# A change to a kernel

A Trainium2 kernel in Tile. Each change is traced through the code before it is run; then its result is given, and at the end why.

## The inputs

From the reference program:

~~~python
D_MODEL = 2048
BATCH = 1
SEQ = 512
DEPTH = 1
N_META = 16
CHUNK = 64
BLOCK = 128
PAD = BLOCK - N_META
CONV_W = 4
EPS = 1e-6
NEG = -1e30
DN_HEADS = 6
DN_DK = 128
DN_DV = 128
GLA_HEADS = 5
GLA_DK = 64
GLA_DV = 128
GLA_RANK = 16
GLA_NORMALIZER = 16.0
FOX_HEADS = 5
FOX_D = 128
DN_W = DN_HEADS * DN_DV
DN_KW = DN_HEADS * DN_DK
GLA_KW = GLA_HEADS * GLA_DK
GLA_W = GLA_HEADS * GLA_DV
FOX_W = FOX_HEADS * FOX_D
MIX_W = DN_W + GLA_W + FOX_W
DN_CONV_CH = 2 * DN_KW + DN_W
COL_SIZES = (DN_KW, DN_KW, DN_W, DN_W, DN_HEADS, DN_HEADS,
             GLA_KW, GLA_KW, GLA_W, GLA_W, GLA_RANK,
             FOX_W, FOX_W, FOX_W, FOX_W, FOX_HEADS)
IN_COLS = sum(COL_SIZES)
kernel_name = 'hymba_style_deltanet_gla_fox_hybrid'
_drawn_inputs = setup_inputs
def setup_inputs(seed: int = 0) -> dict:
    key = jax.random.key(seed)
    ks = jax.random.split(key, 16)
    f32 = jnp.float32
    x = jax.random.normal(ks[0], (BATCH, SEQ, D_MODEL), f32)
    meta_tokens = jax.random.normal(ks[1], (N_META, D_MODEL), f32)
    norm_w = 1.0 + 0.02 * jax.random.normal(ks[2], (DEPTH, D_MODEL), f32)
    w_in = jax.random.normal(ks[3], (DEPTH, D_MODEL, IN_COLS), f32) * D_MODEL ** -0.5
    conv_w = jax.random.normal(ks[4], (DEPTH, CONV_W, DN_CONV_CH), f32) * CONV_W ** -0.5
    a_log = jnp.log(jax.random.uniform(ks[5], (DEPTH, DN_HEADS), f32, 1.0, 16.0))
    dt = jnp.exp(jax.random.uniform(ks[6], (DEPTH, DN_HEADS), f32, math.log(1e-3), math.log(1e-1)))
    dt_bias = dt + jnp.log(-jnp.expm1(-dt))
    dn_norm_w = 1.0 + 0.02 * jax.random.normal(ks[7], (DEPTH, DN_DV), f32)
    w_gk2 = jax.random.normal(ks[8], (DEPTH, GLA_RANK, GLA_KW), f32) * GLA_RANK ** -0.5
    b_gk = 0.1 * jax.random.normal(ks[9], (DEPTH, GLA_KW), f32)
    gla_norm_w = 1.0 + 0.02 * jax.random.normal(ks[10], (DEPTH, GLA_DV), f32)
    b_f = 2.0 + 0.5 * jax.random.normal(ks[11], (DEPTH, FOX_HEADS), f32)
    w_out = jax.random.normal(ks[12], (DEPTH, MIX_W, D_MODEL), f32) * (MIX_W ** -0.5) * (2 * DEPTH) ** -0.5
    final_norm_w = 1.0 + 0.02 * jax.random.normal(ks[13], (D_MODEL,), f32)
    return {'x': x, 'meta_tokens': meta_tokens, 'norm_w': norm_w, 'w_in': w_in, 'conv_w': conv_w,
            'a_log': a_log, 'dt_bias': dt_bias, 'dn_norm_w': dn_norm_w, 'w_gk2': w_gk2,
            'b_gk': b_gk, 'gla_norm_w': gla_norm_w, 'b_f': b_f, 'w_out': w_out,
            'final_norm_w': final_norm_w}
def setup_inputs(seed=0):
    import zlib
    import numpy as np
    out = dict(_drawn_inputs(seed))
    spreads = {}
    factors = {'norm_w': 4.449,
     'a_log': 4.117,
     'dn_norm_w': 8.0,
     'b_gk': 5.891,
     'gla_norm_w': 8.0,
     'b_f': 4.113,
     'final_norm_w': 2.774}
    for name, (base, spread) in spreads.items():
        noise = np.random.default_rng([zlib.crc32(name.encode()), seed]).standard_normal(out[name].shape)
        drawn = base * np.exp(spread * noise) if base else spread * noise
        out[name] = jnp.asarray(drawn.astype(out[name].dtype))
    for name, factor in factors.items():
        out[name] = (out[name] * factor).astype(out[name].dtype)
    return out
~~~

## The kernel

This version passes the check below. Parts that the changes do not touch are left out, as marked.

~~~python
from contextlib import ExitStack
import concourse.bass as bass
import concourse.tile as tile
from concourse import mybir
from concourse._compat import with_exitstack
from concourse.masks import make_identity
F32 = mybir.dt.float32
F32R = mybir.dt.float32r
I32 = mybir.dt.int32
U8 = mybir.dt.uint8
BF16 = mybir.dt.bfloat16
AF = mybir.ActivationFunctionType
ALU = mybir.AluOpType
PSUM = bass.MemoryType.PSUM
DRAM = bass.MemoryType.DRAM
P = 128
D = 2048
KT = D // P
NM = 16
S = 512
T = NM + S
HT = T // 2
NB = S // P
EPS = 1e-6
H = 3
NN = NB * H
BIG = 1e30
LOW = -87.0
DN_HEADS, GLA_HEADS, FOX_HEADS = 6, 5, 5
SH = 8
NK = 8
H1 = 1
SKIP = 0
G1 = 5
R0 = 32
R1 = R0 + 17
def _cols():
    def run(start, n):
        return list(range(start, start + n))
# ... lines 40 to 42 left out
    def add(key, cols):
        name[key] = len(blocks)
        blocks.append(cols)
    for g in range(2):
        for h in range(H * g, H * g + H):
# ... lines 48 to 53 left out
    for p in range(3):
# ... lines 55 to 59 left out
        for h in range(2 * p, min(2 * p + 2, GLA_HEADS)):
            add(("gv", h), run(3724 + P * h, P))
    for h in range(FOX_HEADS):
        for what, start in (("fk", 5660), ("fv", 6300), ("fq", 5020), ("fz", 6940)):
            add((what, h), run(start + P * h, P))
    return gates, [c for b in blocks for c in b], name
GATE_COLS, COLS, BLOCK_OF = _cols()
NBLK = len(COLS) // P
@with_exitstack
def tile_hybrid_trunk(ctx, tc, xT, xtok, mtok, w_gate, w_in, w_out, w_dn, consts, lmask, fin_w, out, dbg=None):
# ... lines 70 to 72 left out
    pool = lambda n, b, **kw: ctx.enter_context(tc.tile_pool(name=n, bufs=b, **kw))
    cst = pool("cst", 1)
    hp = pool("hp", 2 * KT)
    wp = pool("wp", 2)
    six = pool("six", 14)
    wk = pool("wk", 2)
    psb = pool("psb", 4, space=PSUM)
    psm = pool("psm", 4, space=PSUM)
    drp = pool("drp", 1, space=DRAM)
    def row(name, dt=F32):
        return wk.tile([P, 3 + T], dt, tag="row", bufs=7, name=name)
    def t15(name, shape=(P, H, P), dt=F32):
        return wk.tile(list(shape), dt, tag="t15", bufs=6, name=name)
    V, A, G, PE = nc.vector, nc.scalar, nc.gpsimd, nc.tensor
    A.preload_act_table_set("natural_log_exp_and_others")
    def dump(name, ap):
        if name in dbg:
            nc.sync.dma_start(out=dbg[name], in_=ap)
    ident = cst.tile([P, P], F32, name="ident")
# ... lines 92 to 94 left out
    eps_c = cst.tile([P, 1], F32, name="eps_c")
    G.memset(eps_c, EPS)
    half_c = cst.tile([P, 2], F32, name="half_c")
# ... lines 98 to 100 left out
    zero_c = cst.tile([P, 1], F32, name="zero_c")
    G.memset(zero_c, 0.0)
    cpk = cst.tile([P, 101], F32, name="cpk")
# ... lines 104 to 106 left out
    spare_c = cst.tile([P, HT], F32, name="spare_c")
# ... lines 108 to 111 left out
    lmk = cst.tile([P, 6, 32], U8, name="lmk")
    dnws = cst.tile([P, 1], F32, name="dnws")
    def more_constants():
        lm32 = wk.tile([P, 6, 32], I32, tag="t15", bufs=6, name="lm32")
        nc.sync.dma_start(out=cpk[:, 16:], in_=consts[:, 16:101])
        nc.sync.dma_start(out=lm32, in_=lmask)
        V.tensor_copy(lmk, lm32)
        V.tensor_scalar_mul(dnws, dnw, float(P) ** -0.5)
    raws = []
    def load_half(src, name, raw=None):
        if raw is None:
            raw = wp.tile([P, 1024], F32, tag="raw", name=f"raw{name}")
        nc.sync.dma_start(out=raw, in_=src)
        hi = wp.tile([P, 1024], F32R, tag="hi", name=f"whi{name}")
        lo = wp.tile([P, 1024], F32R, tag="lo", name=f"wlo{name}")
        split(raw, hi, lo)
        due[0] += rate[0]
        while due[0] > 0 and chores:
            cost = next(chores[0], None)
            if cost is None:
                chores.pop(0)
            else:
                due[0] -= cost
        return hi, lo
    chores, rate, due = [], [1], [0]
    def split(raw, hi, lo):
        with tc.high_priority(offset=1000000):
            pace[0] = A.copy(hi, raw).ins
            pace[1] = V.tensor_tensor(out=lo, in0=raw, in1=hi.bitcast(F32), op=ALU.subtract).ins
            splits.append(pace[1])
            heads_.append(pace[0])
    pace, splits, heads_, waits = [None, None], [], [], []
    def paced(*ins):
        for x in ins:
            tc.add_manual_dep(x.ins, pace[x.ins.engine == pace[1].engine].name, mybir.DependencyInfo(
                mybir.DependencyClass.NoSync, mybir.DependencyReason.DATA), reason="paced")
    def raw_rows(src, name):
        raw = row(f"raw{name}")[:, : src.shape[-1]]
        nc.sync.dma_start(out=raw, in_=src)
        return raw, name
    def split_rows(raw, name):
        n = raw.shape[-1]
        both = six.tile([P, 2, 512], F32R, tag="six", name=f"w{name}")
        hi, lo = both[:, 0, :n], both[:, 1, :n]
        split(raw, hi, lo)
        return hi, lo
    def part(name, n=512):
        return hp.tile([P, T], F32R, tag="x", name=name)[:, :n]
    order, later, sooner = [], [], []
    PLACE = {
        "pss00": (('gv', 3), 66),
# ... lines 163 to 166 left out
        "pss05": (('gk', 2), 22),
        "pss06": (('gk', 2), 32),
        "pg00": (('gk', 2), 60),
        "pfx00": (('pair', 2), 52),
        "pfx01": (('pair', 2), 90),
        "pfx02": (('pair', 2), 128),
        "pfx03": (('pair', 2), 166),
        "pfx10": (('pair', 3), 86),
        "pfx11": (('pair', 3), 124),
        "pfx12": (('pair', 3), 162),
        "pfx13": (('pair', 3), 200),
        "pfx20": (('pair', 4), 121),
        "pfx21": (('pair', 4), 159),
        "pfx22": (('pair', 4), 197),
        "pfx23": (('pair', 4), 235),
        "pfx30": (('pair', 6), 68),
        "pfx31": (('pair', 6), 106),
        "pfx32": (('pair', 6), 144),
        "pfx33": (('pair', 6), 182),
        "pfx40": (('pa', 0), 46),
        "pfx41": (('pa', 0), 76),
        "pfx42": (('pa', 0), 100),
        "pfx43": (('pa', 0), 124),
        "pss22": (('pair', 1), 4),
        "pss23": (('pair', 1), 20),
        "pss24": (('pair', 1), 36),
        "pss25": (('pair', 1), 52),
        "pss26": (('pair', 1), 68),
        "pg02": (('pair', 1), 90),
        "pss10": (('fk', 0), 84),
        "pss11": (('fk', 0), 90),
        "pss12": (('fv', 0), 16),
# ... lines 199 to 204 left out
    def behind(mm, n):
        later.append((mm.ins, len(order) + n))
    head = {}
    def place(tile, mm, first=True, last=False):
        if tile in PLACE:
            key, n = PLACE[tile]
            if first:
                later.append((mm.ins, (key, n)))
            if last:
                sooner.append((mm.ins, (key, n + 4)))
            if last or not tile.startswith("pfx"):
                PLACE.pop(tile)
    xh, xl = [], []
    rstd = cst.tile([P, T], F32, name="rstd")
    def inproj_part(ps, parts, k0, n, hi, lo, m=P):
        for j in range(n):
            k = k0 + j
            for wt, xx in ((hi, xh), (hi, xl), (lo, xh)):
                for p_, (t0, nt) in zip(ps, parts):
                    mm = PE.matmul(p_[:, :nt], wt[:, j * m : (j + 1) * m], xx[k][:, t0 : t0 + nt],
                                   start=(k == 0 and wt is hi and xx is xh),
                                   stop=(k == KT - 1 and wt is lo))
                    order.append(mm.ins)
    def inproj_begin(key, meta=True, first=0):
        b = BLOCK_OF[key]
        n = (T - first) // 2
        parts = [(first, n), (first + n, n)] if meta else [(NM, S)]
        ps = [psb.tile([P, 512], F32, tag="b", name=f"pp{b}_{i}") for i in range(len(parts))]
        return b, ps, parts
    done = {}
    def inproj(key, meta=True, first=0):
        if key not in done:
            b, ps, parts = inproj_begin(key, meta, first)
            head[key] = len(order)
            for half in range(2):
                inproj_part(ps, parts, 8 * half, 8, *load_half(w_in[b, half], f"{b}_{half}"))
            done[key] = [(p_[:, :n], t0, n) for p_, (t0, n) in zip(ps, parts)]
        return done.pop(key)
    NF = 4
    def first_quarter(i, q):
        return raw_rows(w_in[BLOCK_OF["dz", i], q // 2][:, (q % 2) * 512 : (q % 2 + 1) * 512], f"{i}q{q}")
    xs = {}
    def fetch_x(c):
        xs[c] = six.tile([P, 2, T], F32, tag="six", name=f"xs{c}")
        if c > 0:
            nc.sync.dma_start(out=xs[c], in_=xT[:, 2 * c : 2 * c + 2, :])
    firsts = []
    def fetch_first():
        fetch_x(0)
        for j in range(2):
            nc.sync.dma_start(out=xs[0][:, j], in_=xT[:, j])
            firsts.append(first_quarter(j, 0))
        firsts.extend(first_quarter(i, 0) for i in (2, 3))
        fetch_x(1)
    def load_x(c):
# ... lines 260 to 262 left out
        for j in range(2):
            k = 2 * c + j
            if c == 0 and j == 1:
                wq.append(split_rows(*firsts[0]))
            xh.append(part(f"xh{k}", T))
            xl.append(part(f"xl{k}", T))
            A.activation(xh[k], t[:, j], AF.Copy, scale=nwc[:, k : k + 1])
            V.scalar_tensor_tensor(out=xl[k], in0=t[:, j], scalar=nwc[:, k : k + 1],
                                   in1=xh[k].bitcast(F32), op0=ALU.mult, op1=ALU.subtract)
    pw = psm.tile([P, 512], F32, tag="m", name="warm")
    for i in range(10):
        PE.matmul(pw[:, :P], ones, ones, start=True, stop=True)
    def first_part(ps, q, hi, lo, j):
        k = 4 * q + j
        for wt, xx in ((hi, xh), (hi, xl), (lo, xh)):
            mm = PE.matmul(ps[:, :S], wt[:, j * P : (j + 1) * P], xx[k][:, NM:T],
                      start=(k == 0 and wt is hi and xx is xh), stop=(k == KT - 1 and wt is lo))
        return mm
    fetch_first()
    begun = [inproj_begin(("dz", h), False)[1:] for h in range(NF)]
    for q in range(4):
        wq = []
        load_x(2 * q)
        for i in range(NF):
            if q + i > 0:
                wq.append(split_rows(*(first_quarter(i, q) if q else firsts[i])))
            if i == 1 and q or i == NF - 1 and not q:
                load_x(2 * q + 1)
        for j in range(4):
# ... lines 292 to 301 left out
    ssq = wk.tile([P, 5, 2], F32, tag="ssq", bufs=1, name="ssq")
    rsc = wk.tile([P, 5], F32, tag="rsc", bufs=1, name="rsc")
    G.memset(ssq, 1.0)
    for b in range(5):
        r = NM if b == 4 else P
        for c in range(2):
            t = wp.tile([P, 1024], F32, tag=("raw", "hi", "lo")[(2 * b + c) % 3], name=f"xt{b}{c}")
            src = mtok if b == 4 else xtok[b * P : (b + 1) * P]
            nc.sync.dma_start(out=t[:r], in_=src[:, c * 1024 : (c + 1) * 1024])
            A.activation(t[:r], t[:r], AF.Square, accum_out=ssq[:r, b, c : c + 1])
    V.tensor_tensor(out=rsc, in0=ssq[:, :, 0], in1=ssq[:, :, 1], op=ALU.add)
    A.activation(rsc, rsc, AF.Ln, scale=1.0 / D, bias=eps_c)
    A.activation(rsc, rsc, AF.Exp, scale=-0.5)
    pr = [psm.tile([P, 512], F32, tag="m", name=f"pr{a}") for a in range(2)]
# ... lines 316 to 323 left out
    wgr = wp.tile([P, 1024], F32, tag="raw", name="rawgate")
    nc.sync.dma_start(out=wgr, in_=w_gate)
    wg = []
    for i, tag in enumerate(("hi", "lo")):
        w3 = wp.tile([P, 8, P], F32R, tag=tag, name=f"wg{i}")
        r3 = wgr[:, 512 * i : 512 * i + 512].rearrange("p (k c) -> p k c", c=64)
        A.copy(w3[:, :, 0:64], r3)
        V.tensor_tensor(out=w3[:, :, 64:], in0=r3, in1=w3[:, :, 0:64].bitcast(F32), op=ALU.subtract)
        wg.append(w3)
    def evac(parts, dst, off=0, rows=slice(0, P), scale=None):
        for p_, t0, n in parts:
            o = dst[rows, off + t0 : off + t0 + n]
            if scale is None:
                V.tensor_tensor(out=o, in0=p_[rows], in1=rstd[rows, t0 : t0 + n], op=ALU.mult)
            else:
                V.scalar_tensor_tensor(out=o, in0=p_[rows], scalar=scale, in1=rstd[rows, t0 : t0 + n],
                                       op0=ALU.mult, op1=ALU.mult)
    maxes = []
    def silu(dst, src, name):
        n = src.shape[-1]
        t = row(f"st{name}")[:, :T]
        t = t[:, :n]
        maxes.append(G.tensor_scalar_max(t, src, LOW).ins)
        A.activation(t, t, AF.Exp, scale=-1.0)
        A.activation(t, t, AF.Ln, bias=1.0)
        A.activation(t, t, AF.Exp, scale=-1.0)
        V.tensor_tensor(out=dst, in0=src, in1=t, op=ALU.mult)
    zs, triples = {}, {}
    def z_slot(kind, h):
        if (kind, h // 3) not in triples:
            triples[kind, h // 3] = six.tile([P, 3, T], F32, tag="six", name=f"zs{kind}{h // 3}")
        return triples[kind, h // 3][:, h % 3, :S]
    def gate_z(kind, h, t=None):
        parts = inproj((kind, h), meta=False)
        p_, t0, n = parts[0]
        z = row(f"z{kind}{h}")[:, :T]
        V.tensor_tensor(out=z[:, :S], in0=p_, in1=rstd[:, t0 : t0 + n], op=ALU.mult)
        if t is None:
            t = z_slot(kind, h) if kind == "dz" else z[:, :S]
        silu(t, z[:, :S], f"{kind}{h}")
        zs[kind, h] = t
        if kind == "gz":
            if h >= G1:
                r = row(f"zg{h}")[:, :S]
                nc.sync.dma_start(out=r, in_=zd[DN_HEADS + h])
                V.tensor_tensor(out=t, in0=t, in1=r, op=ALU.mult)
            nc.sync.dma_start(out=zd[DN_HEADS + h], in_=t)
        if kind == "fz":
            nc.sync.dma_start(out=zd[DN_HEADS + GLA_HEADS + h], in_=t)
# ... lines 373 to 375 left out
    pgate = [psm.tile([P, 512], F32, tag="m", name=f"pgate{a}") for a in range(2)]
    for k in range(KT):
        for xx in (xh, xl):
            for a in range(2):
                PE.matmul(pgate[a][:, :HT], wg[k // 8][:, k % 8, :], xx[k][:, a * HT : (a + 1) * HT],
                          start=(k == 0 and xx is xh), stop=(k == KT - 1 and xx is xl))
    for a in range(2):
        h_ = slice(a * HT, (a + 1) * HT)
        g2 = t15(f"g2{a}", (64, HT))
        A.copy(g2, pgate[a][64:, :HT])
        V.tensor_tensor(out=g2, in0=pgate[a][:64, :HT], in1=g2, op=ALU.add)
        V.tensor_tensor(out=misc[:, h_], in0=g2, in1=rstd[:64, h_], op=ALU.mult)
    gcn = six.tile([48, T + 320], F32R, tag="six", name="gcn")
    glr, wgk = gcn[:, :T], gcn[:, T:]
    raw = row("rawgk")[:48, :320]
# ... lines 391 to 394 left out
    V.scalar_tensor_tensor(out=wgk, in0=whi.bitcast(F32), scalar=mcc[:48, 7:8], in1=raw, op0=ALU.mult, op1=ALU.add)
    A.copy(glr[0:32], misc[0:32])
    V.tensor_tensor(out=glr[32:48], in0=misc[0:16], in1=glr[0:16].bitcast(F32), op=ALU.subtract)
    gr = slice(R0, R1)
    gw = six.tile([P, 3, T], F32, tag="six", name="gw")
    scm, gt, ga = gw[:, 0], gw[:, 1], gw[:, 2]
    gd = drp.tile([17, T], F32, name="gd")
    gcol = cst.tile([P, 5, 17], F32, name="gcol")
    def gates():
        esc = cst.tile([P, 1], F32, name="esc")
        A.activation(esc[gr], mcc[gr, 2:3], AF.Exp)
        V.tensor_scalar(gt[gr], misc[gr], mcc[gr, 0:1], mcc[gr, 1:2], ALU.add, ALU.mult)
        V.scalar_tensor_tensor(out=ga[gr], in0=gt[gr], scalar=-1.0, in1=gt[gr], op0=ALU.mult, op1=ALU.min)
        A.activation(ga[gr], ga[gr], AF.Exp)
        A.activation(ga[gr], ga[gr], AF.Ln, bias=1.0)
        V.scalar_tensor_tensor(out=gt[gr], in0=gt[gr], scalar=0.0, in1=ga[gr], op0=ALU.min, op1=ALU.subtract)
# ... lines 411 to 414 left out
        pt = psm.tile([P, 512], F32, tag="m", name="ptg")
# ... lines 416 to 422 left out
    KC = NK * P
    PAIRS = [(h, *b) for h in range(H1, FOX_HEADS) for b in (("fk", "fq"), ("fv", "fz"))][SKIP:]
    ti = drp.tile([len(PAIRS), 4, P, KC], F32, name="ti")
    tw = drp.tile([SH // 2, 4, P, 1024], F32, name="tw")
    zd = drp.tile([DN_HEADS + GLA_HEADS + FOX_HEADS - 1, P, S], F32, name="zd")
    ready = 0
    def steps_of(jobs):
        nonlocal ready
        for kind, out_, in_ in jobs:
            if kind:
                paced(G.dma_start(out=out_, in_=in_, accum_op=ALU.add, max_dma_last_dim=2048))
            else:
                x = G.dma_start(out=out_, in_=in_)
                paced(x)
                if ready < 4:
                    ready += 1
                    tc.add_manual_dep(x.ins, maxes[0].name, mybir.DependencyInfo(
                        mybir.DependencyClass.NoSync, mybir.DependencyReason.DATA), reason="behind")
            yield 1.6 if kind else 1
    def in_jobs(n):
        h, one, two = PAIRS[n]
        w = lambda key, half: w_in[BLOCK_OF[key, h], half][:, :KC]
        o = [ti[n, i] for i in range(4)]
        return [[(0, o[0], w(two, 0)), (0, o[2], w(one, 0)), (0, o[1], w(one, 0)), (0, o[3], w(one, 1))],
                [(1, o[0], w(two, 1)), (1, o[2], w(two, 0))], [(1, o[1], o[0])], [(1, o[3], o[1])]]
    def out_jobs(j):
        w = lambda i, J: w_dn[J, 2 * j + i]
        o = [tw[j, i] for i in range(4)]
        return [[(0, o[0], w(0, 1)), (0, o[2], w(1, 1)), (0, o[1], w(1, 1)), (0, o[3], w(1, 0))],
                [(1, o[0], w(0, 0)), (1, o[2], w(0, 1))], [(1, o[1], o[0])], [(1, o[3], o[1])]]
    def jobs(*groups):
        for st in range(4):
            for g_ in groups:
                chores.append(steps_of(g_[st]))
    xt_ = {}
    def x_sums(ks):
        three = {}
        for k in ks:
            three[k] = six.tile([P, 3, T], F32R, tag="six", name=f"t_{k}")
# ... lines 462 to 476 left out
    def x_last():
        for k in range(NK):
            r = row(f"xe{k}")[:, :T]
            nc.gpsimd.dma_start(out=r.rearrange("p (i t) -> p i t", i=2), in_=xT[:, k : k + 9 : 8, HT:])
            x12, x22 = r[:, :HT], r[:, HT:]
            A.activation(x12, x12, AF.Copy, scale=nwc[:, k : k + 1])
            x = V.scalar_tensor_tensor(out=x22, in0=x22, scalar=nwc[:, k + 8 : k + 9], in1=x12, op0=ALU.mult,
                                       op1=ALU.subtract)
            A.copy(xh[k][:, HT:], x22)
            x = V.tensor_tensor(out=xl[k][:, HT:], in0=x22, in1=xh[k][:, HT:].bitcast(F32), op=ALU.subtract)
        tc.add_manual_dep(kqs[0], x.ins.name, mybir.DependencyInfo(
            mybir.DependencyClass.NoSync, mybir.DependencyReason.DATA), reason="behind")
    third = [0]
    def inproj_pair(n, c1, c2, tmp, each=None):
        h, one, two = PAIRS[n]
        b1, b2 = BLOCK_OF[one, h], BLOCK_OF[two, h]
        ta, tb = tmp[:, :HT], tmp[:, HT:]
        bank = lambda i: psb.tile([P, 512], F32, tag="b", name=f"pp{b1}_{i}")
        lo_, hi_, dead = slice(0, HT), slice(HT, T), slice(NM, HT)
        def product(p_, src, xx, first=False, cols=slice(0, HT)):
            third[0] += 1
            hi, lo = load_half(src, f"{b1}_{len(order)}", raws[0] if third[0] % 3 == 0 and 1 < n and h < FOX_HEADS - 1 else None)
            todo = [(hi, j, i) for j in range(NK) for i in range(2)] + [(lo, j, 0) for j in range(NK)]
            for i, (wt, j, part_) in enumerate(todo):
                m = PE.matmul(p_[:, cols], wt[:, j * P : (j + 1) * P], xx[j][part_][:, cols],
                              start=first and i == 0, stop=i == len(todo) - 1, skip_group_check=True)
                if i == 0 and n + len(order) > head["pair", n]:
                    later.append((m.ins, len(order) - (1 if len(order) == head["pair", n] else NK + 1)))
                order.append(m.ins)
            if each:
                each((len(order) - head["pair", n]) // (3 * NK) - 1)
        head["pair", n] = len(order)
        xs_ = lambda ks, sl: [(xh[k][:, sl], xl[k][:, sl]) for k in ks]
        sums = lambda nm: [xt_[nm, k] for k in range(NK)]
        up, dn = range(NK), range(8, 8 + NK)
        a, b = bank("a"), bank("b")
        product(a, w_in[b1, 0], xs_(up, lo_), True)
        A.copy(ta, a[:, :HT])
        product(b, w_in[b1, 1], xs_(dn, lo_), True)
        V.tensor_tensor(out=c1[:, lo_], in0=b[:, :HT], in1=ta, op=ALU.add)
        product(a, ti[n, 1], sums("t2"))
# ... lines 518 to 520 left out
        V.tensor_tensor(out=tb, in0=d[:, :HT], in1=tb, op=ALU.add)
        def replaced():
            product(a, ti[n, 2], xs_(up, hi_))
            A.copy(spare_c, a[:, :HT])
            V.scalar_tensor_tensor(out=c2[:, hi_], in0=d[:, :HT], scalar=-1.0, in1=spare_c, op0=ALU.mult,
                                   op1=ALU.subtract)
# ... lines 527 to 530 left out
        V.tensor_tensor(out=c1[:, hi_], in0=c[:, :HT], in1=tb, op=ALU.add)
# ... lines 532 to 541 left out
    def conv_silu(key, blk, dst, meta=True):
        t0 = 0 if meta else NM
        pb = row(f"pb{blk}")
        if meta:
            G.memset(pb[:, 0:3], 0.0)
        evac(inproj(key, first=0 if meta else NM - 4), pb, off=3)
        c = row(f"cv{blk}")[:, t0:T]
        V.tensor_scalar_mul(c, pb[:, t0:T], cwc[:, blk, 0:1])
        for w in range(1, 4):
            V.scalar_tensor_tensor(out=c, in0=pb[:, t0 + w : w + T], scalar=cwc[:, blk, w : w + 1], in1=c,
                                   op0=ALU.mult, op1=ALU.add)
        silu(dst[:, t0:], c, f"c{blk}")
    F1 = 0
    heads = ([("dz", h) for h in range(DN_HEADS)] + [("gz", h) for h in range(GLA_HEADS)]
             + [("fz", h) for h in range(FOX_HEADS)])
    heads = heads[:SH] + heads[11 : 11 + F1] + heads[SH:11] + heads[11 + F1 :]
    sub = lambda o, a, b: V.tensor_tensor(out=o, in0=a, in1=b, op=ALU.subtract)
    pairs = range(SH // 2)
    t0, t1 = slice(0, 256), slice(256, 512)
    raw = {}
    def first_sums():
        for j in pairs:
            a, b = (zs[heads[2 * j + i]] for i in range(2))
            raw[j] = r = dict(a11=a[:, t0], a12=b[:, t0], a21=a[:, t1], a22=b[:, t1], s1=zr[j][:, 2, :256], s3=a[:, t1])
            G.tensor_tensor(out=r["s1"], in0=r["a22"], in1=r["a21"], op=ALU.subtract)
            G.tensor_tensor(out=r["s3"], in0=r["a11"], in1=r["a21"], op=ALU.subtract)
    def bsl(b):
        return slice(NM + b * P, NM + (b + 1) * P)
    inverse = {}
    def dn_keys(g):
        st = {}
        hs = range(H * g, H * g + H)
        kT = six.tile([P, H, T], F32, tag="six", name=f"kT{g}")
        def decays():
            gb = six.tile([P, H, T], F32, tag="six", name=f"gb{g}")
            nc.scalar.dma_start(out=gb, in_=gd[6 + H * g : 6 + H * g + H, :].partition_broadcast(P))
            return gb
        gb = decays() if g == 0 else None
        for j, h in enumerate(hs):
            conv_silu(("dk", h), 6 + h, kT[:, j])
        gb = gb or decays()
        kd = six.tile([P, NN, P], F32, tag="six", name=f"kd{g}")
        at = six.tile([P, NN, P], F32, tag="six", name=f"at{g}")
        an = six.tile([P, NN, P], F32, tag="six", name=f"an{g}")
        sk = wk.tile([P, 5, H], F32, tag="sk", name=f"sk{g}")
        kdm = t15(f"kdm{g}", (NM, H, P))
        anm = wk.tile([NM, H, NM], F32, tag="anm", bufs=1, name=f"anm{g}")
        atm = wk.tile([NM, H, NM], F32, tag="atm", bufs=1, name=f"atm{g}")
        cols = wk.tile([P, 4, 5, H], F32, tag="cols", name=f"cols{g}")
# ... lines 591 to 593 left out
        for b in (4, 0, 1, 2, 3):
            r = NM if b == 4 else P
            ts = slice(0, NM) if b == 4 else bsl(b)
            pk = psm.tile([P, 512], F32, tag="m", name=f"pk{g}{b}")
            for j in range(H):
                PE.transpose(pk[:r, j * P : (j + 1) * P], kT[:, j, ts], ident)
            for j in range(H):
                sq = wk.tile([P, P], BF16, tag="sq", name=f"sqk{g}{b}{j}")
# ... lines 602 to 626 left out
        for b in (4, 0, 1, 2, 3):
            r = NM if b == 4 else P
            ts = slice(0, NM) if b == 4 else bsl(b)
            pg = psm.tile([P, 512], F32, tag="m", name=f"pg{g}{b}")
# ... lines 631 to 643 left out
    def dn_inverse(g, st):
        an, anm = st["an"], st["anm"]
        ab_ = six.tile([NN * 4 + H, 1280], F32, tag="six", name=f"ab{g}")
        ab, ot = ab_[:, :1024], ab_[:, 1024:]
        G.memset(ab, 0.0)
        scr = drp.tile([NN * 4, 1024], F32, tag="scr", name=f"scr{g}", bufs=2)
# ... lines 650 to 653 left out
        scm_ = drp.tile([NM, H, NM], F32, tag="scm", name=f"scmeta{g}", bufs=2)
# ... lines 655 to 667 left out
        sc2 = drp.tile([NN * 4 + H, 1024], F32, tag="sc2", name=f"sc2{g}", bufs=2)
        nc.scalar.dma_start(out=sc2, in_=ab)
        iv = six.tile([P, 4, NN, 32], F32, tag="six", name=f"iv{g}")
# ... lines 671 to 675 left out
        for o, x in ((um.rearrange("p h c -> p (h c)"), xm.rearrange("p h c -> p (h c)")),
                     (uc.rearrange("p n c -> p (n c)"), xc.rearrange("p n c -> p (n c)"))):
            waits.append((V.transpose(o, x).ins, len(splits) + SP[g], splits))
        pm = psm.tile([P, NN, 32], F32, tag="m", name=f"pm{g}")
        for n in range(NN):
# ... lines 681 to 687 left out
        pl = psm.tile([P, NN, 32], F32, tag="m", name=f"pl{g}")
# ... lines 689 to 696 left out
        uf = six.tile([P, NN, P], F32, tag="six", name=f"uf{g}")
        G.memset(uf, 0.0)
        for r in range(4):
            s = slice(32 * r, 32 * r + 32)
            x = A.copy(uf[s, :, s], uc[s])
            if g == 1:
                waits.append((x.ins, len(splits) + SP[g] + 1, heads_))
        for q in range(2):
            V.tensor_copy(uf[64 * q : 64 * q + 32, :, 64 * q + 32 : 64 * q + 64], l1[64 * q : 64 * q + 32])
        for q in range(2):
# ... lines 707 to 713 left out
            pn = psm.tile([64, 6, 64], F32, tag="m", name=f"pn{g}{q}")
# ... lines 715 to 721 left out
            pu = psm.tile([64, 6, 64], F32, tag="m", name=f"pu{g}{q}")
# ... lines 723 to 726 left out
    def dn_values(g, st):
        vp = six.tile([P, NN, P], F32, tag="six", name=f"vp{g}")
        vpm = t15(f"vpm{g}", (NM, H, P))
        br = st["br"]
        for j in range(H):
# ... lines 732 to 734 left out
            pv = psm.tile([P, 512], F32, tag="m", name=f"pv{h}")
# ... lines 736 to 739 left out
            pv2 = psm.tile([P, 512], F32, tag="m", name=f"pvm{h}")
# ... lines 741 to 743 left out
    def dn_queries(g, st):
        qT = six.tile([P, H, T], F32, tag="six", name=f"qT{g}")
        for j in range(H):
            conv_silu(("dq", H * g + j), H * g + j, qT[:, j], meta=False)
        st["qT"] = qT
    def dn_mix(g, st):
        kT, kd, at, uf, qT, vp = (st[k] for k in ("kT", "kd", "at", "uf", "qT", "vp"))
        br, nbg = st["br"], st["nbg"]
        py = psm.tile([P, 512], F32, tag="m", name=f"pym{g}")
# ... lines 753 to 756 left out
        p0 = psm.tile([P, 512], F32, tag="m", name=f"ps0{g}")
# ... lines 758 to 761 left out
        sq_ = wk.tile([P, NB, H], F32, tag="sqq", name=f"sqq{g}")
        so_ = wk.tile([P, NB, H], F32, tag="soo", name=f"soo{g}")
        f_ = wk.tile([P, 2, NB, H], F32, tag="ff", name=f"ff{g}")
        egs, egls, ons = {}, {}, {}
        def gated(b):
            pt = psm.tile([P, 512], F32, tag="m", name=f"pt{g}{b}")
            for j in range(H):
                PE.transpose(pt[:, j * P : (j + 1) * P], ons[b][:, j, :], ident)
            for j in range(H):
                o = zs["dz", H * g + j][:, b * P : (b + 1) * P]
                V.scalar_tensor_tensor(out=o, in0=pt[:, j * P : (j + 1) * P], scalar=dnws[:, 0:1], in1=o,
                                       op0=ALU.mult, op1=ALU.mult)
        def soon(mm, b, i):
            if g == 1:
                sooner.append((mm.ins, (("gv", 1), MIX + 62 * b + (0, 22, 42)[i])))
        def late(mm, b, i):
            if g == 1:
                later.append((mm.ins, (("gv", 1), MIX + 62 * b + (0, 17, 36)[i])))
        def scores(b):
            ts = bsl(b)
            p1 = psm.tile([P, 512], F32, tag="m", name=f"pa{g}{b}")
            p2 = psm.tile([P, 512], F32, tag="m", name=f"pq{g}{b}")
# ... lines 784 to 787 left out
            for j in range(H):
                sq = wk.tile([P, P], BF16, tag="sq", name=f"sqq{g}{b}{j}")
# ... lines 790 to 795 left out
            egl = wk.tile([P, H], F32, tag="egl", name=f"egl{g}{b}")
# ... lines 797 to 800 left out
        for b in range(NB):
            ts, eg, egl = bsl(b), egs[b], egls[b]
            pk = psm.tile([P, 512], F32, tag="m", name=f"pks{g}{b}")
# ... lines 804 to 810 left out
            py = psm.tile([P, 512], F32, tag="m", name=f"py{g}{b}")
# ... lines 812 to 818 left out
            if b < NB - 1:
                pn = psm.tile([P, 512], F32, tag="m", name=f"psn{g}{b}")
# ... lines 821 to 832 left out
            po = psm.tile([P, 512], F32, tag="m", name=f"po{g}{b}")
# ... lines 834 to 837 left out
            for j in range(H):
                sq = wk.tile([P, P], BF16, tag="sq", name=f"sqo{g}{b}{j}")
# ... lines 840 to 854 left out
    def tok_values(parts, name, v, t512, t16):
        evac(parts, v)
        pv = psm.tile([P, 512], F32, tag="m", name=f"pv{name}")
        for b in range(NB):
            PE.transpose(pv[:, b * P : (b + 1) * P], v[:, bsl(b)], ident)
        A.copy(t512, pv[:, :512])
        pw = psm.tile([P, 512], F32, tag="m", name=f"pw{name}")
        PE.transpose(pw[:NM, :P], v[:, 0:NM], ident)
        A.copy(t16, pw[:NM, :P])
    kts, qts, ats, kqs = [], [], [], []
    def gla_pair(p):
        R = P if p < 2 else 64
        ne = 2 if p < 2 else 1
        qk = six.tile([P, 3, T], F32, tag="six", name=f"gqk{p}")
# ... lines 869 to 876 left out
        vt3 = six.tile([P, 3, T], F32, tag="six", name=f"gvt{p}")
# ... lines 878 to 887 left out
        for a in range(2):
            pg = psm.tile([P, 512], F32, tag="m", name=f"pgk{p}{a}")
# ... lines 890 to 892 left out
        V.scalar_tensor_tensor(out=t, in0=u, scalar=-1.0, in1=u, op0=ALU.mult, op1=ALU.min)
        A.activation(t, t, AF.Exp)
        A.activation(t, t, AF.Ln, bias=1.0)
        V.scalar_tensor_tensor(out=u, in0=u, scalar=0.0, in1=t, op0=ALU.min, op1=ALU.subtract)
        V.tensor_tensor_scan(gc, gsc[:R], u, 0.0, ALU.mult, ALU.add)
        SC = 1.0 / 16.0
# ... lines 899 to 902 left out
        at = ats[0]
        def masked(i, n):
            return lmk[:, i, :].unsqueeze(1).to_broadcast([P, n, 32])
        prod = spare[:R]
        G.tensor_tensor(out=prod, in0=kT[:, NM:], in1=qT[:, NM:], op=ALU.mult)
        psd = psm.tile([P, 512], F32, tag="m", name=f"psd{p}")
# ... lines 909 to 912 left out
        def scores(s, li):
# ... lines 914 to 922 left out
            if p == 2 and li == 0:
                kqs.append(x.ins)
            if s > 1:
                V.tensor_tensor(out=dv[:, :, 0, :], in0=ref, in1=gv[:, :, 0, :], op=ALU.subtract)
# ... lines 927 to 933 left out
        for li, s in enumerate((64, 32, 16, 8, 4, 2, 1)):
            kx, qx = scores(s, li)
            pss = [psm.tile([P, 512], F32, tag="m", name=f"pss{p}{li}{e}") for e in range(ne)]
# ... lines 937 to 962 left out
        V.tensor_tensor(out=d4, in0=g4[:, :, P - 1 : P].to_broadcast([R, NB, P]), in1=g4, op=ALU.subtract)
# ... lines 964 to 966 left out
        pk = psm.tile([P, 512], F32, tag="m", name=f"pkd{p}")
# ... lines 968 to 971 left out
        dm = wk.tile([P, NM], F32, tag="gdm", name=f"gdm{p}")[:R]
        V.tensor_tensor(out=dm, in0=gc[:, NM - 1 : NM].to_broadcast([R, NM]), in1=gc[:, :NM], op=ALU.subtract)
        A.activation(dm, dm, AF.Exp, scale=SC)
        V.tensor_tensor(out=dm, in0=dm, in1=kT[:, :NM], op=ALU.mult)
        pm = psm.tile([P, 512], F32, tag="m", name=f"pgm{p}")
# ... lines 977 to 982 left out
        eg = wk.tile([P, NB], F32, tag="geg", name=f"geg{p}")[:R]
        A.activation(eg, g4[:, :, P - 1], AF.Exp, scale=SC)
        p0 = psm.tile([P, 512], F32, tag="m", name=f"pg0{p}")
# ... lines 986 to 993 left out
        for b in range(NB - 1):
            pn = psm.tile([P, 512], F32, tag="m", name=f"pgn{p}{b}")
# ... lines 996 to 1000 left out
            V.scalar_tensor_tensor(out=sn, in0=ss[-1], scalar=eg[:, b : b + 1], in1=pn[:R, :P],
                                   op0=ALU.mult, op1=ALU.add)
            ss.append(sn)
        po = [psm.tile([P, 512], F32, tag="m", name=f"pgo{p}{e}") for e in range(ne)]
        for e in range(ne):
# ... lines 1006 to 1016 left out
        for e in range(ne):
            f = wk.tile([P, NB], F32, tag="gso", name=f"gso{p}{e}")
            for b in range(NB):
                sq = wk.tile([P, P], BF16, tag="sq", name=f"gsq{p}{b}{e}")
# ... lines 1021 to 1026 left out
            pt = psm.tile([P, 512], F32, tag="m", name=f"pgt{p}{e}")
# ... lines 1028 to 1037 left out
    ahead_, first_, tiles, zrow = {}, {}, {}, []
    def claim(h):
        for n in ("vf", "zfz"):
            first_[n] = row(f"{n}{h}")[:, :T]
            V.memset(first_[n][:, 0:1], 0.0)
    def fetch(i):
        if i < 6:
            if i % 3 == 0:
                zrow.append(six.tile([P, 3, S], F32, tag="six", name=f"zp{i}"))
            paced(nc.sync.dma_start(out=zrow[-1][:, i % 3], in_=zd[SH + i]))
    def fox_head(h):
        if h not in ahead_:
            ahead_[h] = six.tile([P, 3, T], F32, tag="six", name=f"fqk{h}")
        qk = tiles[h] = ahead_.pop(h)
        kT, qT = qk[:, 0], qk[:, 2]
        def values(v):
            v4 = t15(f"v4{h}", (P, 2 * NB, NM))
            G.tensor_copy(v4, v[:, 0:NM].unsqueeze(1).to_broadcast([P, 2 * NB, NM]))
            pv = psm.tile([P, 512], F32, tag="m", name=f"pvf{h}")
# ... lines 1057 to 1063 left out
            pw = psm.tile([P, 512], F32, tag="m", name=f"pwf{h}")
# ... lines 1065 to 1068 left out
            return vhi, vlo, v3, vm
        if h < H1:
            evac(inproj(("fk", h)), kT)
            v = row(f"vf{h}")[:, :T]
# ... lines 1073 to 1075 left out
        else:
            n = 2 * (h - H1) - SKIP
            if n >= 0:
                inproj_pair(n, kT, qT, tiles[h - 1][:, 1])
# ... lines 1080 to 1082 left out
            v, zr = first_.pop("vf"), first_.pop("zfz")
            inproj_pair(n + 1, v, zr, qk[:, 1], fetch if h == FOX_HEADS - 1 else None)
            G.tensor_tensor(out=v, in0=v, in1=rstd, op=ALU.mult)
            vhi, vlo, v3, vm = values(v)
            G.tensor_tensor(out=zr[:, NM:], in0=zr[:, NM:], in1=rstd[:, NM:], op=ALU.mult)
        if h + 1 < FOX_HEADS:
            ahead_[h + 1] = six.tile([P, 3, T], F32, tag="six", name=f"fqk{h + 1}")
            V.memset(ahead_[h + 1][:, 1, 0:1], 0.0)
        cc = six.tile([P, 2 * T + S], F32, tag="six", name=f"fc{h}")
        z = cc[:, T + S : T + 2 * S]
        if h < H1:
            raws.append(six.tile([P, 1024], F32, tag="six", name="raw3"))
            V.memset(raws[0][:, 0:1], 0.0)
            done["fz", h] = inproj(("fz", h), meta=False)
            x_last()
            gate_z("fz", h)
            claim(h + 1)
            vhi, vlo, v3, vm = values(v)
        else:
            zs["fz", h] = z
            silu(z, zr[:, NM:], f"fz{h}")
            if h + 1 < FOX_HEADS:
                claim(h + 1)
        cb, cm = cc[:, :T], cc[:, T : T + S].rearrange("p (b t) -> p b t", b=NB)
        nc.scalar.dma_start(out=cb, in_=gd[12 + h, :].partition_broadcast(P))
        if h < H1:
            nc.scalar.dma_start(out=z, in_=zd[DN_HEADS + GLA_HEADS + h])
        G.affine_select(out=cm, in_=cb[:, NM:].rearrange("p (b t) -> p b t", b=NB), pattern=[[0, NB], [-1, P]],
# ... lines 1111 to 1114 left out
        hi, lo = (six.tile([P, 3, T], F32R, tag="six", name=f"fp{n}{h}") for n in ("hi", "lo"))
        if h == FOX_HEADS - 1:
            for t in (hi, lo):
                V.memset(t[:, 0, 0:1].bitcast(F32), 0.0)
        p3 = t15(f"fp3{h}", (P, P))
        for b in range(NB):
            m = NM + b * P
            ts = bsl(b)
            pa = psm.tile([P, 512], F32, tag="m", name=f"pfa{h}{b}")
            pd = psm.tile([P, 512], F32, tag="m", name=f"pfd{h}{b}")
# ... lines 1125 to 1127 left out
            sm = wk.tile([P, 4], F32, tag="fsm", name=f"fsm{h}{b}")
# ... lines 1129 to 1139 left out
            px = psm.tile([P, 512], F32, tag="m", name=f"pfx{h}{b}")
# ... lines 1141 to 1150 left out
        pw = psm.tile([P, 512], F32, tag="m", name=f"pfw{h}")
# ... lines 1152 to 1155 left out
        po = psm.tile([P, 512], F32, tag="m", name=f"pfo{h}")
# ... lines 1157 to 1163 left out
        V.tensor_tensor(out=z, in0=po[:, :512], in1=z, op=ALU.mult)
        if h < FOX_HEADS - 1:
            nc.sync.dma_start(out=zd[DN_HEADS + GLA_HEADS + h], in_=z)
    AHEAD = {(0, -1): (1.4, (-1, -2, -3, -4, -5, -6, -7, -8), (0, 1, 2, 3))}
    XSUM = {1: (0, 1, 2), 2: (3, 4, 5), 3: (6, 7)}
    MIX = 10
    PM, SP = (308, 340), (8, 11)
    def ahead(g, i):
        for n in AHEAD.get((g, i), ()):
            if isinstance(n, tuple):
                jobs(*[in_jobs(-k - 1) if k < 0 else out_jobs(k) for k in n])
            else:
                rate[0] = n
# ... lines 1177 to 1196 left out
    kq = [six.tile([P, 3 * S], F32, tag="six", name=f"kq{i}") for i in range(2)]
# ... lines 1198 to 1200 left out
    qts += [kq[0][:, 2 * S :], kq[1][:, :S]]
    ats.append(kq[1][:, S:].rearrange("p (n t) -> p n t", t=P))
    for p in range(3):
        ahead("g", p)
        gla_pair(p)
    for h in range(FOX_HEADS):
        ahead("f", h)
        fox_head(h)
        if h == 0:
            for i in range(G1, GLA_HEADS):
                gate_z("gz", i)
    for h in range(FOX_HEADS):
        dump(f"ofx{h}", zs["fz", h])
    for x, n, list_ in waits:
        tc.add_manual_dep(x, list_[n].name, mybir.DependencyInfo(
            mybir.DependencyClass.NoSync, mybir.DependencyReason.DATA), reason="behind")
    while chores:
        if next(chores[0], None) is None:
            chores.pop(0)
    zr = []
    def load_zr():
        for i in range(SH):
            if i % 2 == 0:
                zr.append(six.tile([P, 3, S], F32, tag="six", name=f"zr{i // 2}"))
            zs[heads[i]] = zr[i // 2][:, i % 2]
            nc.sync.dma_start(out=zs[heads[i]], in_=zd[i])
    plain = heads[SH:]
    NP = len(plain)
    EARLY, LAST = NP - 2, NP - 6
    oparts = {}
    def split_o(i):
        z = zs[plain[i]]
        if i < 6:
            z = zrow[i // 3][:, i % 3]
        elif i < NP - 1:
            z = row(f"zp{i}")[:, :S]
            nc.sync.dma_start(out=z, in_=zd[SH + i])
        hi, lo = part(f"oh{i}"), part(f"ol{i}")
        made = A.copy(hi, z), sub(lo, z, hi.bitcast(F32))
        if i > 1:
            paced(*made)
        oparts[i] = hi, lo
    ops = {}
    def operand(n):
        for j in pairs:
            t, r = part(f"{n}_{j}"), raw[j][n]
            paced(A.copy(t[:, t0], r), sub(t[:, t1], r, t[:, t0].bitcast(F32)))
            ops[n, j] = [t[:, t0], t[:, t1]]
    CUT = 384
    acc, wl = {}, {}
    free = []
    def begin(tb, cc, load=True):
        if not free:
            t = six.tile([P, 3, 512], F32, tag="six", name=f"accs{len(acc)}")
            free.extend(t[:, i] for i in range(3))
        acc[tb, cc] = free.pop(0)
        if load:
            nc.gpsimd.dma_start(out=acc[tb, cc], in_=xtok[tb * P : (tb + 1) * P, cc * 512 : (cc + 1) * 512])
    def mms(p_, o, w, s, first, last):
        for n, (o_, w_) in enumerate(((o[0], w[0]), (o[0], w[1]), (o[1], w[0]))):
            mm = PE.matmul(p_, o_[:, s], w_, start=(first and n == 0), stop=(last and n == 2), skip_group_check=True)
            order.append(mm.ins)
    halves = lambda w: [[t[:, j * 512 : (j + 1) * 512] for t in w] for j in range(2)]
    def load_last(kp):
        raw = wp.tile([P, 1024], F32, tag="raw", name=f"rawl{kp}")
        nc.sync.dma_start(out=raw, in_=w_out[3, kp])
        for j in range(2):
            hi, lo = part(f"wlh{kp}{j}"), part(f"wll{kp}{j}")
            split(raw[:, j * 512 : (j + 1) * 512], hi, lo)
            wl[2 * kp + j] = hi, lo
    def add(tb, cc, p_, c=slice(0, 512), op=ALU.add):
        a = acc[tb, cc][:, c]
        V.tensor_tensor(out=a, in0=a, in1=p_[:, c], op=op)
    ss = wk.tile([P, 4, 5], F32, tag="fss", bufs=1, name="fss")
    rr = wk.tile([P, 4], F32, tag="frs", bufs=1, name="frs")
    def square(tb, cc, c=slice(0, 512), n=0):
        sq = row(f"sqf{tb}{cc}{n}")
        A.activation(sq[:, c], acc[tb, cc][:, c], AF.Square, accum_out=ss[:, tb, cc + n : cc + n + 1])
    def weigh(tb, cc):
        G.tensor_tensor(out=acc[tb, cc], in0=acc[tb, cc], in1=fw[cc], op=ALU.mult)
    def run(pa, cc, kp, first, last):
        w = halves(load_half(w_out[cc, kp], f"o{cc}_{kp}"))
        for j in range(2):
            for tb in range(4):
                mms(pa[tb], oparts[2 * kp + j], w[j], slice(tb * P, (tb + 1) * P), first and j == 0, last and j == 1)
    def banks(where, name):
        if where is psb:
            return [psb.tile([P, 512], F32, tag="b", name=f"{name}{k}") for k in range(4)]
        return [psm.tile([P, 512], F32, tag="m", name=f"{name}{k}") for k in range(4)]
    def differences():
        for j in pairs:
            r = raw[j]
            paced(V.scalar_tensor_tensor(out=r["a11"], in0=r["s1"], scalar=-1.0, in1=r["a11"], op0=ALU.mult,
                                         op1=ALU.subtract))
            r["s2"] = r["a11"]
# ... lines 1296 to 1317 left out
        paced(V.scalar_tensor_tensor(out=r["a12"], in0=r["a12"], scalar=-1.0, in1=r["s2"], op0=ALU.mult,
                                     op1=ALU.subtract))
        r["s4"] = r["a12"]
    for mm, (key, n) in sooner:
        tc.add_manual_dep(order[head[key] + n], mm.name, mybir.DependencyInfo(
            mybir.DependencyClass.NoSync, mybir.DependencyReason.DATA), reason="sooner")
    for mm, n in later:
        n = head[n[0]] + n[1] if isinstance(n, tuple) else n
        tc.add_manual_dep(mm, order[n].name, mybir.DependencyInfo(
# ... lines 1327 to 1331 left out
    def load_s(src, name):
        nw[0] += 1
        if nw[0] < 0 or nw[0] % 3:
            return load_half(src, name)
        raw = six.tile([P, 1024], F32, tag="six", name=f"raw{name}")
        nc.sync.dma_start(out=raw, in_=src)
        hi, lo = (six.tile([P, 1024], F32R, tag="six", name=f"w{i}{name}") for i in ("hi", "lo"))
        split(raw, hi, lo)
        return hi, lo
    def product(p_, n, weights, first, last):
        for j in pairs:
            w = halves(load_s(weights(j), f"{n}{j}"))
            for k in range(4):
                tb, c = k // 2, k % 2
                mms(p_[k], ops[n, j], w[c], slice(tb * P, (tb + 1) * P), first and j == 0, last and j == pairs[-1])
    def take(p_, h, J):
        for k in range(4):
            add(2 * h + k // 2, 2 * J + k % 2, p_[k], op=ALU.subtract if J else ALU.add)
# ... lines 1350 to 1391 left out
    for tb in range(4):
        cuts = 2 if tb == 3 else 1
        for n in range(cuts):
            c = slice(0, 512) if cuts == 1 else slice(CUT, 512) if n else slice(0, CUT)
            p_ = psm.tile([P, 512], F32, tag="m", name="pz") if n else pa[tb]
# ... lines 1397 to 1455 left out
def kernel(**inputs):
    import concourse.bacc as bacc
    from concourse.bass_utils import run_bass_kernel_spmd
    arrays = _layout(**inputs)
    nc = bacc.Bacc("TRN2", target_bir_lowering=False, num_devices=1)
    args = {n: nc.dram_tensor(f"in_{n}", a.shape, mybir.dt.from_np(a.dtype), kind="ExternalInput").ap()
            for n, a in arrays.items()}
    out = nc.dram_tensor("out_0", (S, D), F32, kind="ExternalOutput").ap()
    with tile.TileContext(nc, schedule_with_timeline_sim=True) as tc:
        tile_hybrid_trunk(tc, *args.values(), out)
    r = run_bass_kernel_spmd(nc, [{f"in_{n}": a for n, a in arrays.items()}], core_ids=[0])
    return r.results[0]["out_0"].reshape(1, S, D)
~~~

## The check

Each version is built for the chip and then run in the instruction-level simulator with its race detector on. The run must end, and the outputs must be finite and agree with the reference within bounds. A version can fail by a data race, a semaphore race, a deadlock, NaN or inf, wrong values, a read of memory that it has not written, or a refusal by the build. The simulator fills memory that was never written with NaN and refuses most reads of bytes that still belong to an earlier tile. Tile gives a tile its slot at its first write; tiles of one tag take their slots in the order in which the code first writes them, while other ready work may be reordered; a deadlock over slots is found when the kernel is built.

## Change 1, to the kernel above

~~~diff
--- before.py
+++ after.py
@@ -167,32 +167,33 @@
         "pss05": (('gk', 2), 22),
         "pss06": (('gk', 2), 32),
         "pg00": (('gk', 2), 60),
-        "pfx00": (('pair', 2), 52),
-        "pfx01": (('pair', 2), 90),
-        "pfx02": (('pair', 2), 128),
-        "pfx03": (('pair', 2), 166),
-        "pfx10": (('pair', 3), 86),
-        "pfx11": (('pair', 3), 124),
-        "pfx12": (('pair', 3), 162),
-        "pfx13": (('pair', 3), 200),
-        "pfx20": (('pair', 4), 121),
-        "pfx21": (('pair', 4), 159),
-        "pfx22": (('pair', 4), 197),
-        "pfx23": (('pair', 4), 235),
-        "pfx30": (('pair', 6), 68),
-        "pfx31": (('pair', 6), 106),
-        "pfx32": (('pair', 6), 144),
-        "pfx33": (('pair', 6), 182),
+        "pfx00": (('pair', 2), 96),
+        "pfx01": (('pair', 2), 134),
+        "pfx02": (('pair', 2), 172),
+        "pfx03": (('pair', 2), 210),
+        "pfx10": (('pair', 3), 122),
+        "pfx11": (('pair', 3), 160),
+        "pfx12": (('pair', 3), 198),
+        "pfx13": (('pair', 3), 236),
+        "pfx20": (('pair', 4), 148),
+        "pfx21": (('pair', 4), 186),
+        "pfx22": (('pair', 4), 224),
+        "pfx23": (('pair', 4), 262),
+        "pfx30": (('pair', 6), 64),
+        "pfx31": (('pair', 6), 102),
+        "pfx32": (('pair', 6), 140),
+        "pfx33": (('pair', 6), 178),
         "pfx40": (('pa', 0), 46),
         "pfx41": (('pa', 0), 76),
         "pfx42": (('pa', 0), 100),
         "pfx43": (('pa', 0), 124),
-        "pss22": (('pair', 1), 4),
-        "pss23": (('pair', 1), 20),
-        "pss24": (('pair', 1), 36),
-        "pss25": (('pair', 1), 52),
-        "pss26": (('pair', 1), 68),
-        "pg02": (('pair', 1), 90),
+        "pss21": (('pair', 1), 36),
+        "pss22": (('pair', 1), 48),
+        "pss23": (('pair', 1), 62),
+        "pss24": (('pair', 1), 78),
+        "pss25": (('pair', 1), 94),
+        "pss26": (('pair', 1), 110),
+        "pg02": (('pair', 1), 132),
         "pss10": (('fk', 0), 84),
         "pss11": (('fk', 0), 90),
         "pss12": (('fv', 0), 16),
@@ -495,7 +496,7 @@
         lo_, hi_, dead = slice(0, HT), slice(HT, T), slice(NM, HT)
         def product(p_, src, xx, first=False, cols=slice(0, HT)):
             third[0] += 1
-            hi, lo = load_half(src, f"{b1}_{len(order)}", raws[0] if third[0] % 3 == 0 and 1 < n and h < FOX_HEADS - 1 else None)
+            hi, lo = load_half(src, f"{b1}_{len(order)}", raws[0] if third[0] % 3 == 0 and 2 < n and h < FOX_HEADS - 1 else None)
             todo = [(hi, j, i) for j in range(NK) for i in range(2)] + [(lo, j, 0) for j in range(NK)]
             for i, (wt, j, part_) in enumerate(todo):
                 m = PE.matmul(p_[:, cols], wt[:, j * P : (j + 1) * P], xx[j][part_][:, cols],
@@ -1088,11 +1089,12 @@
         if h + 1 < FOX_HEADS:
             ahead_[h + 1] = six.tile([P, 3, T], F32, tag="six", name=f"fqk{h + 1}")
             V.memset(ahead_[h + 1][:, 1, 0:1], 0.0)
+        if h == H1:
+            raws.append(six.tile([P, 1024], F32, tag="six", name="raw3"))
+            V.memset(raws[0][:, 0:1], 0.0)
         cc = six.tile([P, 2 * T + S], F32, tag="six", name=f"fc{h}")
         z = cc[:, T + S : T + 2 * S]
         if h < H1:
-            raws.append(six.tile([P, 1024], F32, tag="six", name="raw3"))
-            V.memset(raws[0][:, 0:1], 0.0)
             done["fz", h] = inproj(("fz", h), meta=False)
             x_last()
             gate_z("fz", h)
~~~

### Trace

1. The diff in order.
   - PLACE, `pfx00..pfx03`: offsets from `pair 2` go from 52/90/128/166 to 96/134/172/210. PE order edges only; psm tag "m" tiles.
   - `pfx10..13`: `pair 3`, 122 to 236. `pfx20..23`: `pair 4`, 148 to 262. `pfx30..33`: 4 lower.
   - `pss21` is added at `pair 1`, 36; `pss22..26` move to 48..110; `pg02` moves from 90 to 132.
   - `product`: the `raws[0]` condition goes from `1 < n` to `2 < n`, which concerns the DMA target of a weight half.
   - `fox_head`: `raw3` (tag "six", 14 slots) is created and memset at `h == H1`, after `fqk2` and before `fc1`, instead of at h = 0 after `fqk1`.

2. Do the larger offsets stay inside `order`? `todo` has 8*2 + 8 = 24 matmuls per product. Products a and b, the third product, and the rest are partly left out. The seven-product Strassen-like form gives 168 per pair, which fits the old `pfx03` at 166 of `pair 2`. Then `pair 2` + 210 is `pair 3` + 42, `pair 3` + 236 is `pair 4` + 68, and `pair 4` + 262 is `pair 5` + 94. The `sooner` entries add 4, at most 266. The old 235 on `pair 4` already crossed into `pair 5`. Entries of `order` continue through pair 7, so every index exists.

3. Can the added name fail to match? `pss = [psm.tile(... name=f"pss{p}{li}{e}")` runs li = 0..6, so level 1 of p = 2 exists, and `place` looks it up with `if tile in PLACE`. The calls are left out; an unmatched key would merely be unused. A duplicate key in the omitted entries would simply be overwritten in the dict. No failure comes from the name.

4. Do the edges form a cycle directly? `later` puts a matmul behind `order[head + n]`; `sooner` puts `order[head + n + 4]` behind it. For `pss21` the `later` point is 36, next 48, 62, 78, 94, 110, 132. They increase with code order. For `pfx`: 96/100, 134/138, 172/176, 210/214. Attention 1 starts at `pair 3` + 122, after `pair 3` + 42 where attention 0 ends. Attention 2 starts at `pair 4` + 148, after `pair 4` + 68. Attention 3 starts at `pair 6` + 64, that is `pair 5` + 232, after `pair 5` + 94. The sequences stay monotone.

5. Does `pg02` at 132 starve psm? Tag "m" is first written in code order, so head 0's `pvf0` comes after gla_pair(2)'s tiles. Pairs 0 and 1 accumulate only in psb through `bank`. Head 0's attention begins at `pair 2` + 96, beyond `pair 1` + 132. Pair 1's matmuls at 36..132 need nothing from tag "m": their evacuations go to `spare_c`, a `cst` tile, and to `kT`/`v`/`zr` and `tmp`, whose tiles `fqk0`, `fqk1`, `vf1`, `zfz1` are already claimed by memset. No wait leads back.

6. `raws[0]` before `raws` has an element? The conditional expression evaluates `raws[0]` only when the condition holds. fox_head(1) runs pairs 0 and 1, and `2 < n` excludes them; then `h == H1` appends. fox_head(2) runs pair 2 (excluded) and pair 3 (allowed). `third[0]` is 15..21 in pair 2 and 22..28 in pair 3, so the first use is third = 24. The list has its element by then. With `SKIP = 0`, n = 2*(h − 1), so the numbering is right. `raws[0]` is [P,1024]; the in-jobs use KC = 8*128 = 1024 columns, and `w_in[b, half]` halves match what `load_half` loads elsewhere. The DMA fills all of it before `split` reads it, so there is no NaN. Reuse for third = 27 and on is ordered by tracked accesses.

7. Slot deadlock on "six", the riskiest part. During pairs 0 to 3 live tiles include eight `t_k`. While gla_pair(2) is stretched, `kq0`, `kq1`, `gqk2`, `gvt2` are also live, plus `fqk0`, `fqk1`: 8 + 4 + 2 = 14. Formerly `raw3` was next in line; now `fc0` is next, then `fphi0`, `fplo0`, `fqk2`, `raw3`, `fc1`. Are any of these needed before `pair 1` + 132? Of tag "six", pair 1 writes only `tmp` of `fqk1`, which is held. After gla_pair(2) ends, four slots return: `fc0`, hi, lo, `fqk2` fill them, 14 again.

8. `raw3` is the fifteenth, needing one release. Does its need precede the release? The candidate is `fqk0`: pair 0 used its middle third as `tmp`, and the use of its other parts is in left-out lines. Worst case, it is held until attention 0 ends, after `pfx03` at `pair 3` + 42. Third = 24 covers `pair 3` + 48..71. Attention 0 needs `order` only up to 42, and `sooner` holds 46 behind `pfx03`. The matmuls up to 47 belong to thirds 22 and 23, whose raws come from tag "raw". The tail matmuls `pfw0`, `pfo0` carry no printed edge past 48, so they can run while 48 waits for its weights. The suspicion ends in a stall at worst, not a cycle.

9. Does pair 2 itself get `fqk2`? It comes before `raw3` in the tag, so it now has one competitor fewer than before. Easier than the old order.

10. `fc1` now waits until attention 0 ends past `pair 3` + 42. Does pair 3 need something behind `fc1`? `silu(z, zr...)` writes into `fc1`, holding rows `zfz1` and `stfz1`; then `claim(2)` writes `vf2`, `zfz2`. Live rows once attention 0 has ended: `vhi1`, `vlo1`, `zfz1`, `stfz1`, `vf2`, `zfz2` = 6 of 7. The claim does not depend on the silu result, so pair 3 can write its rows. Pair 3's `tmp` is in `fqk2`, held.

11. Pair 4 needs `fqk3`, which follows `fc1`, `fphi1`, `fplo1`. These need attention 0's `fc0`, hi and lo, free after `pair 3` + 42, before `pair 4`. `fqk3` takes another release such as `fqk0` or `fqk1`. The same shift repeats for head 2: `fc2`, hi and lo follow attention 1 at `pair 4` + 68, and pair 5's rows come through `claim(3)` independently. Pair 6 needs `fqk4`, by which time attention 2 (`pair 5` + 94) has ended.

12. Values and legality: no arithmetic changes; the moved memset is a Vector fp32 write to SBUF column 0; size 4096 bytes lies under the tag's 6336. The semaphores and bank guards follow tracked accesses. `raw3` is last used at h = 3, so its release is unchanged.

13. Weighing: no direct fault was found. The riskiest access is third = 24's DMA into `raw3`, six matmuls after the `pfx03` pin; `2 < n` together with `raws.append` at `h == H1` closes the initialisation, and step 8 closes the slot. The residual risk is a slot cycle through left-out parts of `fox_head` and `gla_pair`. The forecast is a pass.

Verdict before the run: it passes the check (chance of passing: 80 in 100).

### Result

The version passed the check.

## Why change 1 passed

A near version deadlocked:

~~~text
DeadlockException: Deadlock detected!
Tile fqk2_8198 (needed by I-8199, InstMemset from kernel.py::1091) is waiting for a slot of tag 'six' of pool 'six' (bufs=14); all of that tag's slots are held by fc0_7465, fphi0_7618, fplo0_7619, fqk0_7137, fqk1_7463, raw3_7466, t_0_5938, t_1_5940, t_2_5942, t_3_6733, t_4_6735, t_5_6737, t_6_7367, t_7_7369.
Tile pp48_a_8542 (needed by I-8550, InstMatmult from kernel.py::502) is waiting for a slot of tag 'b' of pool 'psb' (bufs=4); all of that tag's slots are held by pp47_a_8321, pp47_b_8322, pp47_c_8478, pp47_d_8415.
[cut]
~~~

From that version to this one:

~~~diff
--- before.py
+++ after.py
@@ -497,5 +497,5 @@
         def product(p_, src, xx, first=False, cols=slice(0, HT)):
             third[0] += 1
-            hi, lo = load_half(src, f"{b1}_{len(order)}", raws[0] if third[0] % 3 == 0 and 1 < n and h < FOX_HEADS - 1 else None)
+            hi, lo = load_half(src, f"{b1}_{len(order)}", raws[0] if third[0] % 3 == 0 and 2 < n and h < FOX_HEADS - 1 else None)
             todo = [(hi, j, i) for j in range(NK) for i in range(2)] + [(lo, j, 0) for j in range(NK)]
             for i, (wt, j, part_) in enumerate(todo):
@@ -1090,9 +1090,10 @@
             ahead_[h + 1] = six.tile([P, 3, T], F32, tag="six", name=f"fqk{h + 1}")
             V.memset(ahead_[h + 1][:, 1, 0:1], 0.0)
+        if h == H1:
+            raws.append(six.tile([P, 1024], F32, tag="six", name="raw3"))
+            V.memset(raws[0][:, 0:1], 0.0)
         cc = six.tile([P, 2 * T + S], F32, tag="six", name=f"fc{h}")
         z = cc[:, T + S : T + 2 * S]
         if h < H1:
-            raws.append(six.tile([P, 1024], F32, tag="six", name="raw3"))
-            V.memset(raws[0][:, 0:1], 0.0)
             done["fz", h] = inproj(("fz", h), meta=False)
             x_last()
~~~

The easiest break was the tag "six" slot count, once `pfx00`..`pfx03` were moved to `pair 2` + 96..210. That keeps `fc0`, `fphi0`, `fplo0` and `fqk0` alive into pair 3.

The near version has the same offsets but writes `raw3` at h = 0. Its message lists 14 holders: those four, `fqk1`, `raw3` and eight `t_k`. `fqk2`, the destination of pair 2's evacuations, is fifteenth. All four "b" banks are held by `pp47` tiles, so `pp48_a` waits too. The likely cycle is that pair 2 cannot drain without `fqk2`, `fqk2` needs a tile of head 0's attention, and that attention is pinned behind pair 2 and pair 3 matmuls.

With `if h == H1:` after the `fqk2` memset, `fqk2` takes the fourteenth slot and `raw3` comes fifteenth. `2 < n` keeps pair 2 off `raws[0]`. With seven products per pair, thirds 15, 18 and 21 would otherwise want it while attention 0 still holds its tiles, likely the same cycle (not run). The first use is then third 24, at `pair 3` + 48, after the last pin at `pair 3` + 42.

The rule, from the check's description and the message: slots of a tag are taken at first write, in code order, so where all of that tag's slots are held and none can come free first, a tile must not stand ahead of one that its own release depends on.

On a chip. No chip run of this version is shown, and a pass in the simulator leaves that open.

The trace in hindsight. The forecast was right. Steps 7 and 8 decided it: 8 `t_k`, `fqk0`, `fqk1`, `fc0`, `fphi0`, `fplo0` and `fqk2` make 14, and `raw3` as fifteenth is first needed at `pair 3` + 48, past + 42.

Two details are false, and neither changes the forecast. Step 5 says that `fqk0` is claimed by a memset; the printed code has no such memset, and `fqk0` is first written by the `evac` of `fk` for head 0. Step 11 offers the slot of `fqk0` to `fqk3`, but by its own order `raw3`, `fc1`, `fphi1` and `fplo1` come first and take the four slots that attention 0 returns. On that count `fqk3` waits for a tile of attention 1, such as `fqk1`, whose last pin is at `pair 4` + 68.

Step 9 said only "Easier than the old order"; the near message shows that order was fatal with the new offsets. Step 6 closed `2 < n` on list initialisation, and the condition's effect on slots in pair 2 was left unsaid.

Steps 2, 6 and 8 rested on seven products per pair, partly left out, and steps 7 to 11 on left-out tile uses. The pass settles the doubt about a slot cycle in step 13.

To carry over. When matmul pins are moved later in a Tile kernel, list the tag's live tiles at the new points, and, where they fill its slots and none can be released before the drain, check that the tile needed to drain those matmuls is first written before any optional staging buffer, whose own first use must come after a release.
